# A change to a kernel

A Trainium2 kernel in Tile. Each change is traced through the code before it is run; then its result is given, and at the end why.

## The inputs

From the reference program:

~~~python
D_MODEL = 1024
BATCH = 1
SEQ = 512
DEPTH = 2
CHUNK = 64
Q_BLOCK = 128
HEAD_DIM = 64
D_MIX = D_MODEL
A_HEADS = 6
A_LEFT_CHUNKS = 8
A_REL_MAX = 128
A_NUM_REL = CHUNK + A_REL_MAX
B_HEADS = 5
IDX_HEADS = 8
IDX_DIM = 32
TOPK_MAX = 256
C_HEADS = 5
C_Q_RANK = 384
C_KV_RANK = 256
C_NOPE = 64
C_ROPE = 32
C_V = 64
D_FF = 2816
ROPE_THETA = 10000.0
EPS = 1e-6
NEG = -1e30
A_W = A_HEADS * HEAD_DIM
B_W = B_HEADS * HEAD_DIM
C_W = C_HEADS * C_V
IN_SIZES = (A_W, A_W, A_W, B_W, B_W, B_W, IDX_HEADS * IDX_DIM, IDX_DIM, IDX_HEADS,
            C_Q_RANK, C_KV_RANK, C_ROPE)
D_IN = 3 * A_W + 3 * B_W + IDX_HEADS * IDX_DIM + IDX_DIM + IDX_HEADS + C_Q_RANK + C_KV_RANK + C_ROPE
DEPTH_2 = 1
N_MEM = 256
FOX_HEADS = D_MODEL // HEAD_DIM
FOX_W = FOX_HEADS * HEAD_DIM
SB_HEADS = D_MODEL // HEAD_DIM
SB_W = SB_HEADS * HEAD_DIM
LRU_W = D_MODEL
LRU_BLOCKS = D_MODEL // HEAD_DIM
LRU_BW = LRU_W // LRU_BLOCKS
LRU_CONV = 4
LRU_C = 8.0
MEM_HEADS = 4
MEM_W = MEM_HEADS * MEM_HD
def setup_inputs(seed=0):
    out = dict(first_inputs(seed))
    for name, value in second_inputs(seed + 1).items():
        if name != "x":
            out[name + "_2"] = value
    return out
def setup_inputs(seed=0):
    import zlib
    import numpy as np
    out = dict(_drawn_inputs(seed))
    spreads = {}
    factors = {'ffn1_norm': 3.017,
     'mix_norm': 2.918,
     'a_rel_bias': 4.658,
     'c_q_norm': 8.0,
     'c_kv_norm': 8.0,
     'ffn2_norm': 3.848,
     'attn_norm_g_2': 6.161,
     'mem_norm_g_2': 8.0,
     'fox_q_norm_g_2': 8.0,
     'fox_k_norm_g_2': 8.0,
     'lru_conv_b_2': 4.781,
     'lru_b_a_2': 46.94,
     'lru_b_x_2': 40.879,
     'mem_q_norm_g_2': 8.0,
     'mem_k_norm_g_2': 8.0,
     'b_gate_2': 29.943,
     'ffn_norm_g_2': 14.202,
     'ffn_conv_b_2': 40.447}
    for name, (base, spread) in spreads.items():
        noise = np.random.default_rng([zlib.crc32(name.encode()), seed]).standard_normal(out[name].shape)
        drawn = base * np.exp(spread * noise) if base else spread * noise
        out[name] = __import__('jax').numpy.asarray(drawn.astype(out[name].dtype))
    for name, factor in factors.items():
        out[name] = (out[name] * factor).astype(out[name].dtype)
    return out
~~~

## The kernel

This version passes the check below. Parts that the changes do not touch are left out, as marked.

~~~python
import numpy as np
from contextlib import ExitStack
import concourse.bass as bass
import concourse.tile as tile
from concourse import mybir
import concourse._compat as _compat
def _warn_once_fixed(msg, *args, **kwargs):
    pass
_compat.warn_once_per_call_stack = _warn_once_fixed
_compat.log.warn_once_per_call_stack = _warn_once_fixed
FT = mybir.dt.float32
FR = mybir.dt.float32r
AF = mybir.ActivationFunctionType
OP = mybir.AluOpType
P = 128
S = 512
D = 1024
KD = 8
DFF = 2816
NF = 22
HALVES = ((0, 12), (12, 22))
DEPTH = 2
NEG = -1e30
EPS = 1e-6
A_H, B_H, C_H = 6, 5, 5
OFF = (0, 128, 384, 768)
SLOTS = {"hs": 8, "ys": 8, "qk": 4, "v": 4, "pt": 6}
PRM = {}
NPRM = 0
def _prm(name, n):
    global NPRM
    PRM[name] = NPRM
    NPRM += n
for _l in range(DEPTH):
    _prm(f"ffn1_{_l}", 8)
    _prm(f"mix_{_l}", 8)
    _prm(f"ffn2_{_l}", 8)
    _prm(f"cq_{_l}", 3)
    _prm(f"ckv_{_l}", 2)
_prm("final", 8)
for _n, _c in (("attn2", 8), ("memn", 8), ("ffnn2", 8), ("fqg", 1), ("fkg", 1), ("cw", 32), ("cb", 8), ("ba", 8),
               ("bx", 8), ("lam", 8), ("mqg", 2), ("mkg", 2), ("bg", 32), ("fcw", 66), ("fcb", 22), ("bf", 1)):
    _prm(_n, _c)
def _cols(W, cols):
    K = W.shape[0]
    return W[:, cols].reshape(K // P, P, len(cols)).transpose(1, 0, 2).reshape(P, -1)
def _tiles(W, n=P):
    K, N = W.shape
    return np.ascontiguousarray(
        W.reshape(K // P, P, N // n, n).transpose(2, 1, 0, 3).reshape(N // n, P, K // P * n))
def _down(W):
    out = []
    for a, b in HALVES:
        g = (b - a) // 2
        h = W[a * P:b * P].reshape(2, g, P, 8, P).transpose(3, 0, 2, 1, 4).reshape(16, P, g * P)
        out.append(np.ascontiguousarray(h))
    return out
def _rot_table(dim, rows):
    inv = (np.float32(10000.0) ** (-np.arange(0, dim, 2, dtype=np.float32) / np.float32(dim))).astype(np.float32)
    ang = (np.arange(S, dtype=np.float32)[None, :] * inv[:, None]).astype(np.float32)
    c, s = np.cos(ang).astype(np.float32), np.sin(ang).astype(np.float32)
    c = np.concatenate([c, c], 0)
    s = np.concatenate([-s, s], 0)
    r = rows // dim
    return np.tile(c, (r, 1)), np.tile(s, (r, 1))
def layout(i):
# ... lines 67 to 77 left out
    for n in ("fox_q_norm_g", "fox_k_norm_g"):
        pc.append(np.tile(j[n], 2)[:, None])
# ... lines 80 to 89 left out
    at = {"fq": 0, "fk": 1024, "fv": 2048, "ff": 3072, "lx": 3088, "lg": 4112, "sq": 5136, "sk": 6160, "sv": 7184,
          "mq": 8208}
# ... lines 92 to 112 left out
    for l in range(DEPTH):
# ... lines 114 to 139 left out
        o[f"wo_{l}"] = _tiles(i["w_out"][l])
        rel = np.clip(ar(P)[:, None] + 384 - ar(S)[None, :], -63, 128) + 63
        o[f"rel_{l}"] = np.ascontiguousarray(i["a_rel_bias"][l][:, rel])
    cb, sb = _rot_table(64, P)
# ... lines 144 to 148 left out
    fold[0:32] = np.tile(e, (1, 4))
    fold[32:64] = np.tile(e, (1, 4))
# ... lines 151 to 154 left out
class Build:
    def __init__(self, ctx, tc, I):
        self.tc, self.nc, self.I = tc, tc.nc, I
        nc = self.nc
        e = ctx.enter_context
        self.hlp = e(tc.tile_pool(name="hlp", bufs=1))
        self.wp = e(tc.tile_pool(name="wp", bufs=3))
        self.xp = e(tc.tile_pool(name="xp", bufs=1))
        self.fp = e(tc.tile_pool(name="fp", bufs=7))
        self.sp = e(tc.tile_pool(name="sp", bufs=2))
        self.cp = e(tc.tile_pool(name="cp", bufs=1))
        self.np_ = e(tc.tile_pool(name="np_", bufs=1))
        self.tp = e(tc.tile_pool(name="tp", bufs=12))
        self.pp = e(tc.tile_pool(name="pp", bufs=8, space=bass.MemoryType.PSUM))
        self.dp = e(tc.tile_pool(name="dp", bufs=1, space=bass.MemoryType.DRAM))
        self.prm = self.cp.tile([P, NPRM], FT, name="prm")
        nc.sync.dma_start(self.prm, I["prm"])
        self.cst = self.cp.tile([P, 2 * P], FT, name="cst")
        nc.sync.dma_start(self.cst, I["cst"])
        self.ident = self.cst[:, :P]
        self.ones = self.cp.tile([P, 1], FT, name="ones")
        nc.vector.memset(self.ones, 1.0)
        self.x = []
        self.wc = 0
        self.pend = []
    def hl(self, tag):
        return self.hlp.tile([P, 2, S], FR, name=tag, bufs=SLOTS[tag])
    def f(self):
        return self.fp.tile([P, S], FT, name="f")
    def mx(self):
        return self.xp.tile([P, S], FT, name="x", bufs=8)
    def ps(self):
        return self.pp.tile([P, S], FT, name="ps")
    def tiny(self, n=1):
        t = self.tp.tile([P, 8], FT, name="tiny")
        return t[:, :n]
    def g(self, name, k=0):
        c = PRM[name] + k
        return self.prm[:, c:c + 1]
    def load_x(self):
        for k in range(KD):
            t = self.mx()
            self.nc.sync.dma_start(t, self.I["xT"][k])
            self.x.append(t)
    def weights(self, ap, n):
        nc = self.nc
        raw = self.wp.tile([P, 1024], FT, name="raw", bufs=2)
        h = self.wp.tile([P, 1024], FR, name="wh", bufs=4)
        lo = self.wp.tile([P, 1024], FR, name="wl", bufs=4)
        nc.sync.dma_start(raw[:, :n], ap)
        nc.scalar.activation(h[:, :n], raw[:, :n], AF.Copy)
        self.wc += 1
        e = nc.vector if self.wc % 2 else nc.gpsimd
        e.tensor_sub(lo[:, :n], raw[:, :n], h[:, :n].bitcast(FT))
        return h, lo
    def split(self, dst, src, rows=slice(0, P), cols=slice(0, S), eng=None):
        nc = self.nc
        nc.scalar.activation(dst[rows, 0, cols], src, AF.Copy)
        (eng or nc.vector).tensor_sub(dst[rows, 1, cols], src, dst[rows, 0, cols].bitcast(FT))
    def mm3(self, out, wh, wl, xh, xl, start, stop):
        mm = self.nc.tensor.matmul
        mm(out, wh, xh, start=start, stop=False)
        mm(out, wh, xl, start=False, stop=False)
        mm(out, wl, xh, start=False, stop=stop)
    def proj(self, out, w, hs, off=0, m=P, stride=None, start=True, stop=True):
        wh, wl = w
        stride = stride or m
        n = len(hs)
        for k, h in enumerate(hs):
            c = slice(k * stride + off, k * stride + off + m)
            self.mm3(out, wh[:, c], wl[:, c], h[:, 0, :], h[:, 1, :], start and k == 0, stop and k == n - 1)
    def rstd(self, xs, d):
        nc = self.nc
        acc = None
        for k, x in enumerate(xs):
            q = self.f()
            nc.scalar.activation(q, x, AF.Square)
            if acc is None:
                acc = q
            else:
                nc.gpsimd.tensor_add(acc, acc, q)
        pt = self.ps()
        for t in range(4):
            nc.tensor.matmul(pt[:, t:t + 1], acc[:, t * P:(t + 1) * P], self.ones[:, 0:1], start=True, stop=True)
        m, y = self.tiny(4), self.np_.tile([P, 4], FT, name="rc", bufs=3)
        nc.vector.tensor_scalar(m, pt[:, 0:4], 1.0 / d, EPS, op0=OP.mult, op1=OP.add)
        self.rsqrt(y, m, 4)
        pb = self.ps()
        for t in range(4):
            nc.tensor.transpose(pb[:, t * P:(t + 1) * P], y[:, t:t + 1].to_broadcast([P, P]), self.ident)
        rb = self.np_.tile([P, S], FT, name="rb", bufs=2)
        nc.scalar.activation(rb, pb, AF.Copy)
        return rb, y
    def rsqrt(self, y, m, n):
        nc = self.nc
        e = self.tiny(n)
        nc.vector.memset(e, -0.5)
        nc.gpsimd.tensor_tensor(y, m, e, op=OP.pow)
        t = self.tiny(n)
        for _ in range(1):
            nc.vector.tensor_mul(t, y, y)
            nc.vector.tensor_mul(t, t, m)
            nc.vector.tensor_scalar(t, t, -0.5, 1.5, op0=OP.mult, op1=OP.add)
            nc.vector.tensor_mul(y, y, t)
    def scaled(self, x, g, tag="hs"):
        nc = self.nc
        t = self.hl(tag)
        nc.scalar.activation(t[:, 0, :], x, AF.Copy, scale=g)
        nc.vector.scalar_tensor_tensor(t[:, 1, :], x, g, t[:, 0, :].bitcast(FT), op0=OP.mult, op1=OP.subtract)
        return t
    def norm(self, name, spill=False):
        hs = [self.scaled(self.x[k], self.g(name, k)) for k in range(KD)]
        rb, rc = self.rstd(self.x, D)
        if spill:
            self.xd = self.dp.tile([KD, P, S], FT, name="xd", bufs=2)
            for k in range(KD):
                self.nc.sync.dma_start(self.xd[k], self.x[k])
        return hs, rb, rc
    def add_back(self, n, po):
        t = self.f()
        self.nc.sync.dma_start(t, self.xd[n])
        self.x[n] = self.mx()
        self.nc.vector.tensor_add(self.x[n], t, po)
    def hidden_tag(self, n):
        return "ys" if n < 8 else "qk" if n < 12 else "v" if n < 16 else "pt"
    def ffn(self, f, l):
        nc, I = self.nc, self.I
        hs, rb, _ = self.norm(f"ffn{f}_{l}")
        for half, (a, b) in enumerate(HALVES):
            hid = []
            for n in range(a, b):
# ... lines 286 to 296 left out
                nc.vector.tensor_mul(u, u, ga)
                t = self.hl(self.hidden_tag(n))
                self.split(t, u)
                hid.append(t)
            kg = (b - a) // 2
            wd = I[f"wd{f}{'ab'[half]}_{l}"]
            for n in range(KD):
                po = self.ps()
                for q in range(2):
                    w = self.weights(wd[2 * n + q], kg * P)
                    self.proj(po, w, hid[q * kg:(q + 1) * kg], start=q == 0, stop=q == 1)
                nc.vector.scalar_tensor_tensor(self.x[n], po, 0.5, self.x[n], op0=OP.mult, op1=OP.add)
    def head(self, q, k, rows, bias, v, sub, y, mask=None, tmp=None):
        nc = self.nc
        st = self.sp.tile([P, 1280], FT, name="st")
        for i in range(4):
            n = (i + 1) * P
            c = slice(OFF[i], OFF[i] + n)
            ps = self.ps()
            t = slice(i * P, (i + 1) * P)
            self.mm3(ps[:, :n], q[rows, 0, t], q[rows, 1, t], k[rows, 0, :n], k[rows, 1, :n], True,
                     mask is None)
            if mask is not None:
                nc.tensor.matmul(ps[:, t], self.idb, mask, start=False, stop=True)
            mn, sm = self.tiny(), self.tiny()
            nc.vector.tensor_tensor_reduce(st[:, c], ps[:, :n], bias(i), -1.0, 3e38, OP.add, OP.min, mn)
            nc.scalar.activation(st[:, c], st[:, c], AF.Exp, bias=mn, scale=-1.0, accum_out=sm)
            nc.vector.reciprocal(sm, sm)
            nc.gpsimd.tensor_scalar(st[:, c], st[:, c], sm, 0.0, op0=OP.mult, op1=OP.add)
        self.mix_values(st, v, sub, y, tmp)
    def stick(self, q, k, rows, v, sub, y, tmp):
        nc = self.nc
        st = self.sp.tile([P, 1280], FT, name="st")
        for i in range(4):
            n = (i + 1) * P
            ps = self.ps()
            t = slice(i * P, (i + 1) * P)
            self.mm3(ps[:, :n], q[rows, 0, t], q[rows, 1, t], k[rows, 0, :n], k[rows, 1, :n], True, False)
            nc.tensor.matmul(ps[:, t], self.idb, self.sbm, start=False, stop=True)
            r = self.f()
            o = OFF[i]
            nc.scalar.activation(r[:, :n], ps[:, :n], AF.Sigmoid, scale=-1.0)
            nc.scalar.activation(st[:, o:o + n], ps[:, :n], AF.Sigmoid)
            b = r[:, :n][:, ::-1]
            nc.vector.tensor_tensor_scan(b, b, b, 1.0, op0=OP.mult, op1=OP.min)
            nc.gpsimd.tensor_mul(st[:, o:o + n - 1], st[:, o:o + n - 1], r[:, 1:n])
        self.mix_values(st, v, sub, y, tmp)
    def mix_values(self, st, v, sub, y, tmp):
        nc = self.nc
        po = self.ps()
        for j in range(4):
            pt = self.ps()
            for i in range(j, 4):
                nc.tensor.transpose(pt[:, i * P:(i + 1) * P], st[:, OFF[i] + j * P:OFF[i] + (j + 1) * P], self.ident)
            w = self.hl("pt") if j != 3 else w1
            if j == 1:
                w1 = w
            c = slice(j * P, S)
            self.split(w, pt[:, c], cols=self.packed(j))
            self.pv(po, v, j, sub, w, c, j == 0, j == 3)
        self.fold(po, y, tmp)
    def packed(self, j):
        return slice(0, P) if j == 3 else slice(j * P, S)
    def vview(self, v):
        return v.rearrange("p a b -> p (a b)").rearrange("p (j h x d) -> p j h x d", j=4, h=2, x=2)
    def pv(self, po, v, j, sub, w, c, start, stop):
        va = v.rearrange("p a b -> p (a b)")
        o = j * 256 + sub * P
        b = self.packed(j)
        self.nc.tensor.matmul(po[:, c], va[:, o:o + P], w[:, 0, b], start=start, stop=False)
        self.nc.tensor.matmul(po[:, c], va[:, o:o + P], w[:, 1, b], start=False, stop=stop)
    def fold(self, po, y, tmp):
        t = self.f() if tmp is None else tmp
        self.nc.scalar.activation(t[0:64], po[64:128], AF.Copy)
        self.nc.vector.tensor_add(y, po[0:64], t[0:64])
    def values(self, ps, vs, t, rc, heads, off=0):
        nc = self.nc
        for p, v in enumerate(vs):
            nh = min(2, heads - 2 * p)
            src = ps[:, off + p * P:off + p * P + nh * 64].rearrange("p (h d) -> p h d", d=64)
            vv = self.vview(v)
            nc.scalar.activation(vv[:, t, :nh, 0, :], src, AF.Copy, scale=rc)
            nc.vector.scalar_tensor_tensor(vv[:, t, :nh, 1, :], src, rc, self.vview(v.bitcast(FT))[:, t, :nh, 0, :],
                                           op0=OP.mult, op1=OP.subtract)
    def tokens(self, hs, ws, wn, kg, n, done, nt=4):
        K = len(hs)
        for t in range(nt):
            out = self.ps()
            c = slice(t * P, (t + 1) * P)
            for k in range(K):
                wh, wl = ws[k // kg]
                o = (k % kg) * wn
                self.mm3(out[:, :n], hs[k][:, 0, c], hs[k][:, 1, c], wh[:, o:o + n], wl[:, o:o + n],
                         k == 0, k == K - 1)
            done(t, out)
    def rope(self, ps, rb, scale, tab, r, rows=slice(0, P), tag="qk", src=None):
        nc = self.nc
        f, g = self.f(), self.f()
        src = src or rows
        nc.vector.scalar_tensor_tensor(f[rows], ps[src], scale, rb[src], op0=OP.mult, op1=OP.mult)
        n = rows.stop
        for a in range(0, n, 2 * r):
# ... lines 399 to 405 left out
        return t
    def plain(self, ps, rb, scale):
        nc = self.nc
        f = self.f()
        nc.vector.scalar_tensor_tensor(f, ps, scale, rb, op0=OP.mult, op1=OP.mult)
        t = self.hl("qk")
        self.split(t, f, eng=nc.gpsimd)
        return t
    def table(self, k):
        t = self.mx()
        self.nc.sync.dma_start(t, self.I["tabs"][k])
        return t
    def out_tile(self, y):
        t = self.hl("ys")
        self.split(t, y, eng=self.nc.gpsimd)
        return t
    def mix(self, l):
        nc, I = self.nc, self.I
        hs, rb, rc = self.norm(f"mix_{l}", spill=True)
# ... lines 425 to 428 left out
        win = I[f"win_{l}"]
        def tile_of(n):
            w = self.weights(win[n], D)
            ps = self.ps()
            self.proj(ps, w, hs)
            return ps
        yslots = {}
        def yout(head):
            t, s = divmod(head, 2)
            if t // 2 not in yslots:
                yslots[t // 2] = self.hlp.tile([P, 2, S], FT, name="ys", bufs=SLOTS["ys"])
            return yslots[t // 2][64 * s:64 * s + 64, t % 2, :]
        qi = [self.rope(tile_of(n), rb, 1.0, (ci, si), 16, tag="pt") for n in range(2)]
        ps = tile_of(2)
        f = self.f()
        nc.vector.tensor_mul(f, ps, rb)
# ... lines 445 to 447 left out
        nc.tensor.matmul(pr[:96], self.cst[64:128, P:P + 96], f[64:128], start=True, stop=True)
        ki, kr = self.hl("pt"), self.mx()
        self.split(ki, pk)
        nc.scalar.activation(kr[64:96], pr[64:96], AF.Copy)
        wh, wl = self.weights(I[f"wiw_{l}"], 64)
        pw = self.ps()
        for t in range(4):
            c = slice(t * P, (t + 1) * P)
            for k in range(KD):
                self.mm3(pw[:, 8 * t:8 * t + 8], hs[k][:, 0, c], hs[k][:, 1, c], wh[:, 8 * k:8 * k + 8],
                         wl[:, 8 * k:8 * k + 8], k == 0, k == KD - 1)
        iw = self.np_.tile([P, 4, 16], FT, name="iw")[:, :, :8]
        for t in range(4):
            nc.vector.tensor_scalar(iw[:, t, :], pw[:, 8 * t:8 * t + 8], rc[:, t:t + 1], 0.0625, op0=OP.mult, op1=OP.mult)
        sel = [None] + [self.mx() for _ in range(3)]
        for i in range(1, 4):
            n = (i + 1) * P
            t = slice(i * P, (i + 1) * P)
            sc = sel[i][:, :n]
            for h in range(8):
                r = slice(32 * (h % 4), 32 * (h % 4) + 32)
                q = qi[h // 4]
                ps = self.ps()
                self.mm3(ps[:, :n], q[r, 0, t], q[r, 1, t], ki[r, 0, :n], ki[r, 1, :n], True, True)
                e = self.f()
                nc.scalar.activation(e[:, :n], ps[:, :n], AF.Relu)
                if h:
                    nc.vector.scalar_tensor_tensor(sc, e[:, :n], iw[:, i, h:h + 1], sc, op0=OP.mult, op1=OP.add)
                else:
                    nc.vector.tensor_scalar(sc, e[:, :n], iw[:, i, h:h + 1], None, op0=OP.mult)
            nc.vector.memset(sc[0:64, n - 64:n], NEG)
        lat = []
        for n in range(5):
            ps = tile_of(3 + n)
            f = self.f()
            nc.vector.tensor_mul(f, ps, rb)
            lat.append(f)
        cq = [self.scaled(lat[n], self.g(f"cq_{l}", n), "ys") for n in range(3)]
        ckv = [self.scaled(lat[3 + n], self.g(f"ckv_{l}", n), "ys") for n in range(2)]
        rq, _ = self.rstd(lat[:3], 384)
        rk, rkc = self.rstd(lat[3:], 256)
        mq = self.mx()
        nc.vector.tensor_scalar(mq[0:64], rq[0:64], 96.0 ** -0.5, None, op0=OP.mult)
        nc.vector.scalar_tensor_tensor(mq[64:128], rq[64:128], 96.0 ** -0.5, tk[64:128], op0=OP.mult, op1=OP.mult)
        wkn = self.weights(I[f"wukv_{l}"][0], 640)
        wv = self.weights(I[f"wukv_{l}"][1], 640)
        cv = [self.hl("v") for _ in range(3)]
        self.tokens(ckv, [wv], 320, 2, 320, lambda t, p: self.values(p, cv, t, rkc[:, t:t + 1], C_H))
        for p in range(3):
            m = P if p < 2 else 64
            pkn = self.ps()
            self.proj(pkn[:m], wkn, ckv, off=p * P, m=m, stride=320)
            for s in range(2 if p < 2 else 1):
                h = 2 * p + s
                k = self.hl("qk")
                f = self.f()
                a = slice(64 * s, 64 * s + 64)
                nc.vector.tensor_mul(f[0:64], pkn[a], rk[a])
                nc.sync.dma_start(f[64:96], kr[64:96])
                self.split(k, f[0:96], rows=slice(0, 96), eng=nc.gpsimd)
                w = self.weights(I[f"wuq_{l}"][h], 384)
                pq = self.ps()
                self.proj(pq, w, cq)
                f, g = self.f(), self.f()
                nc.vector.tensor_mul(f, pq, mq)
                nc.scalar.activation(g[64:96], f[96:128], AF.Copy)
                nc.vector.tensor_add(f[64:96], f[64:96], g[64:96])
                q = self.hl("qk")
                self.split(q, f[0:96], rows=slice(0, 96), eng=nc.gpsimd)
                self.head(q, k, slice(0, 96), lambda i: dmask[:, S - (i + 1) * P:], cv[p], s, yout(11 + h))
        wa = [self.weights(I[f"wav_{l}"][g], 768) for g in range(4)]
        av = [self.hl("ys") for _ in range(3)]
        self.tokens(hs, wa, 384, 2, 384, lambda t, p: self.values(p, av, t, rc[:, t:t + 1], A_H))
        for p in range(3):
            q = self.plain(tile_of(8 + 2 * p), rb, 0.125)
            k = self.plain(tile_of(9 + 2 * p), rb, 1.0)
            for s in range(2):
                bt = self.f()
                nc.sync.dma_start(bt, I[f"rel_{l}"][2 * p + s])
                nc.gpsimd.memset(bt[0:64, 448:512], NEG)
                self.head(q, k, slice(64 * s, 64 * s + 64), lambda i: bt[:, S - (i + 1) * P:], av[p], s, yout(2 * p + s))
        cb, sb = self.table(0), self.table(1)
        wb = [self.weights(I[f"wbv_{l}"][g], 640) for g in range(4)]
        bv = [self.hl("v") for _ in range(3)]
        self.tokens(hs, wb, 320, 2, 320, lambda t, p: self.values(p, bv, t, rc[:, t:t + 1], B_H))
        for i in range(1, 4):
            sc = sel[i][:, :(i + 1) * P]
            for _ in range(16):
                m8 = self.tiny(8)
                nc.vector.max(m8, sc)
                nc.vector.match_replace(sc, m8, sc, -3e38)
            nc.vector.tensor_scalar(sc, sc, -2e38, NEG, op0=OP.is_gt, op1=OP.mult)
        for p in range(3):
            r = slice(0, P if p < 2 else 64)
            psq = tile_of(14 + 2 * p)
            q = self.rope(psq, rb, 0.125, (cb, sb), 32, r)
            if p < 2:
                k = self.rope(tile_of(15 + 2 * p), rb, 1.0, (cb, sb), 32, r)
            else:
                k = self.rope(psq, rb, 1.0, (cb, sb), 32, r, src=slice(64, 128))
            for s in range(2 if p < 2 else 1):
                self.head(q, k, slice(64 * s, 64 * s + 64),
                          lambda i: sel[i][:, :(i + 1) * P] if i else dmask[:, 384:],
                          bv[p], s, yout(6 + 2 * p + s))
        ys = [self.hl("hs") for _ in range(KD)]
        order = (0, 1, 2, 6, 7, 3, 4, 5)
        for k in order:
            self.split(ys[k], yslots[k // 2][:, k % 2, :])
        po = {}
        w = {}
        def part(n, ks):
            if n not in po:
                w[n] = self.weights(I[f"wo_{l}"][n], D)
                po[n] = self.ps()
            for k in ks:
                c = slice(k * P, (k + 1) * P)
                self.mm3(po[n], w[n][0][:, c], w[n][1][:, c], ys[k][:, 0, :], ys[k][:, 1, :], k == 0, k == 5)
        for n in range(3):
            part(n, order[:-1])
# ... lines 567 to 572 left out
    def final(self):
        nc = self.nc
        rb, _ = self.rstd(self.x, D)
        for k in range(KD):
            nc.vector.scalar_tensor_tensor(self.x[k], self.x[k], self.g("final", k), rb, op0=OP.mult, op1=OP.mult)
    def consts2(self):
        nc = self.nc
        BF = mybir.dt.bfloat16
        c = self.cp
        self.bones = c.tile([P, 2], FT, name="bones")
# ... lines 583 to 585 left out
        self.idb = c.tile([P, P], BF, name="idb")
# ... lines 587 to 591 left out
        self.sbm = c.tile([P, P], BF, name="sbm")
# ... lines 593 to 596 left out
        self.fxm = c.tile([P, P], BF, name="fxm")
        nc.vector.tensor_copy(self.fxm, t[:, P:2 * P])
        self.lru_c = c.tile([P, 8], FT, name="lru_c")
        lam = self.prm[:, PRM["lam"]:PRM["lam"] + 8]
        e = self.tiny(8)
        nc.scalar.activation(e, lam, AF.Abs)
        nc.scalar.activation(e, e, AF.Exp, scale=-1.0)
        nc.scalar.activation(e, e, AF.Ln, bias=self.ones[:, 0:1])
        m = self.tiny(8)
        nc.vector.tensor_scalar(m, lam, -1.0, 0.0, op0=OP.mult, op1=OP.max)
        nc.vector.tensor_add(m, m, e)
        nc.vector.tensor_scalar(self.lru_c, m, -8.0, None, op0=OP.mult)
        self.gq8 = c.tile([P, 3], FT, name="gq8")
        nc.vector.tensor_scalar(self.gq8[:, 0:1], self.g("fqg"), 0.125, None, op0=OP.mult)
        nc.vector.tensor_scalar(self.gq8[:, 1:3], self.prm[:, PRM["mqg"]:PRM["mqg"] + 2], -0.0625, None, op0=OP.mult)
        self.mixed = [self.mx() for k in range(KD)]
    def col_rms(self, fs, sel, d, n):
        nc = self.nc
        nt = fs[0].shape[-1] // P
        pt = self.ps()
        acc = None
        for f in fs:
            q = self.f()[:, :nt * P]
            nc.scalar.activation(q, f, AF.Square)
            if acc is None:
                acc = q
            else:
                nc.gpsimd.tensor_add(acc, acc, q)
        for t in range(nt):
            nc.tensor.matmul(pt[:, n * t:n * t + n], acc[:, t * P:(t + 1) * P], sel, start=True, stop=True)
        m, y = self.tiny(nt * n), self.np_.tile([P, 8], FT, name="cr", bufs=4)[:, :nt * n]
        nc.vector.tensor_scalar(m, pt[:, :nt * n], 1.0 / d, EPS, op0=OP.mult, op1=OP.add)
        self.rsqrt(y, m, nt * n)
        return y
    def col_bcast(self, y, n, nt=4):
        nc = self.nc
        pb = self.ps()
        if n > 1:
            w = self.f()
            nc.vector.tensor_copy(w.rearrange("p (a d) -> p a d", d=P // n)[:, :nt * n],
                                  y.unsqueeze(2).to_broadcast([P, nt * n, P // n]))
        for t in range(nt):
            src = w[:, t * P:(t + 1) * P] if n > 1 else y[:, t:t + 1].to_broadcast([P, P])
            nc.tensor.transpose(pb[:, t * P:(t + 1) * P], src, self.ident)
        return pb
    def qknorm(self, ps, rb, gain):
        nc = self.nc
        f = self.f()
        nc.vector.tensor_mul(f, ps, rb)
        y = self.col_rms([f], self.bones, 64, 2)
        pb = self.col_bcast(y, 2)
        nc.vector.scalar_tensor_tensor(f, pb, gain, f, op0=OP.mult, op1=OP.mult)
        t = self.hl("qk")
        self.split(t, f, eng=nc.gpsimd)
        return t
    def vgroup(self, hs, name, grp, rc):
        w = [self.weights(self.I[name][2 * grp + q], 1024) for q in range(2)]
        vs = [self.hl("v") for _ in range(2)]
        self.tokens(hs, w, 256, 4, 256, lambda t, p: self.values(p, vs, t, rc[:, t:t + 1], 4))
        return vs
    def branch(self, n, ys, hs, rb):
        nc, I = self.nc, self.I
        for d in range(KD):
# ... lines 660 to 675 left out
    def conv(self, out, x, taps, b):
        nc = self.nc
        n = len(taps)
        nc.vector.tensor_scalar(out, x, taps[n - 1], b, op0=OP.mult, op1=OP.add)
        for d in range(1, n):
            nc.vector.scalar_tensor_tensor(out[:, d:], x[:, :S - d], taps[n - 1 - d], out[:, d:],
                                           op0=OP.mult, op1=OP.add)
    def ring(self, name, i):
        return self.rings[name][i % len(self.rings[name])]
    def fox(self, hs, rb, rc):
        nc, I = self.nc, self.I
# ... lines 687 to 703 left out
        dc = self.dp.tile([16, S], FT, name="dc")
        nc.sync.dma_start(dc, cum)
        fq = self.np_.tile([P, 4, 16], FT, name="iw")
        nc.scalar.activation(fq.rearrange("p a b -> p (a b)"), pq[:, :64], AF.Copy)
        ys = []
# ... lines 709 to 722 left out
                def bias(i):
                    t = self.ring("bt", i)
                    n = (i + 1) * P
                    nc.gpsimd.tensor_scalar(t[:, :n], fb[:, :n], -1.0, fq[:, i, h:h + 1], op0=OP.mult, op1=OP.add)
                    return t[:, :n]
# ... lines 728 to 731 left out
    def lru(self, hs, rb, rc):
        nc, I = self.nc, self.I
        wa = self.weights(I["w2la_"], D)
        wx = self.weights(I["w2lx_"], D)
        ys = []
        for d in range(KD):
# ... lines 738 to 771 left out
            nc.gpsimd.tensor_mul(v, v, u)
            nc.scalar.activation(v, v, AF.Tanh, scale=float(np.sqrt(2 / np.pi)))
            nc.vector.scalar_tensor_tensor(u, v, 1.0, u, op0=OP.add, op1=OP.mult)
            nc.vector.scalar_tensor_tensor(u, u, 0.5, xc, op0=OP.mult, op1=OP.mult)
            ys.append(self.out_tile(u))
        self.branch(1, ys, hs, rb)
    def sb(self, hs, rb, rc):
        nc, I = self.nc, self.I
        ys = []
        for p in range(8):
            if p % 2 == 0:
                vs = self.vgroup(hs, "w2sv", p // 2, rc)
            qk = []
            for nm, scale in (("w2sq", 0.125), ("w2sk", 1.0)):
                w = self.weights(I[nm][p], D)
                ps = self.ps()
                self.proj(ps, w, hs)
                qk.append(self.plain(ps, rb, scale))
            y = self.ring("y", p)
            for s in range(2):
                self.stick(qk[0], qk[1], slice(64 * s, 64 * s + 64), vs[p % 2], s, y[64 * s:64 * s + 64],
                           self.ring("fold", s))
            ys.append(self.out_tile(y))
        self.branch(2, ys, hs, rb)
    def memkv(self):
        nc, I = self.nc, self.I
        M = 256
        xs = []
        for k in range(0, KD, 2):
            t = self.f()
            nc.sync.dma_start(t.rearrange("p (a b) -> p a b", a=2), I["memT"][k:k + 2].rearrange("a p b -> p a b"))
            xs += [t[:, :M], t[:, M:]]
        hs = []
        for k in range(KD):
            if k % 2 == 0:
                t = self.hl("qk")
            o = slice((k % 2) * M, (k % 2) * M + M)
            g = self.g("memn", k)
            nc.scalar.activation(t[:, 0, o], xs[k], AF.Copy, scale=g)
            nc.vector.scalar_tensor_tensor(t[:, 1, o], xs[k], g, t[:, 0, o].bitcast(FT), op0=OP.mult, op1=OP.subtract)
            hs.append(t[:, :, o])
        y = self.col_rms(xs, self.ones[:, 0:1], D, 1)
        pb = self.col_bcast(y, 1, 2)
        rb = self.f()
        nc.scalar.activation(rb[:, :M], pb[:, :M], AF.Copy)
        mk = []
        for h in range(4):
            fs = []
            for d in range(2):
                w = self.weights(I["w2mk"][2 * h + d], D)
                ps = self.ps()
                self.proj(ps[:, :M], w, hs)
                f = self.f()[:, :M]
                nc.vector.tensor_mul(f, ps[:, :M], rb[:, :M])
                fs.append(f)
            yk = self.col_rms(fs, self.ones[:, 0:1], 256, 1)
            pb = self.col_bcast(yk, 1, 2)
            t = self.hl("v")
            for d in range(2):
                nc.vector.scalar_tensor_tensor(fs[d], pb[:, :M], self.g("mkg", d), fs[d], op0=OP.mult, op1=OP.mult)
                self.split(t, fs[d], cols=slice(d * M, d * M + M))
            mk.append(t)
        mv = []
        for c in range(2):
            ws = [self.weights(I["w2mv"][4 * c + g], 1024) for g in range(4)]
            ps = [self.ps() for _ in range(2)]
            for k in range(KD):
                wh, wl = ws[k // 2]
                o = slice((k % 2) * 512, (k % 2) * 512 + 512)
                for t in range(2):
                    a = slice(t * P, (t + 1) * P)
                    self.mm3(ps[t], hs[k][:, 0, a], hs[k][:, 1, a], wh[:, o], wl[:, o], k == 0, k == KD - 1)
            row = []
            for t in range(2):
                v = self.hl("pt")
                nc.scalar.activation(v[:, 0, :], ps[t], AF.Copy, scale=y[:, t:t + 1])
                nc.vector.scalar_tensor_tensor(v[:, 1, :], ps[t], y[:, t:t + 1], v[:, 0, :].bitcast(FT),
                                               op0=OP.mult, op1=OP.subtract)
                row.append(v)
            mv.append(row)
        self.mk, self.mv = mk, mv
    def mem(self, hs, rb, rc):
        nc, I = self.nc, self.I
        M = 256
        ys = []
        for h in range(4):
            fs = []
            for d in range(2):
                w = self.weights(I["w2mq"][2 * h + d], D)
# ... lines 861 to 863 left out
                nc.vector.tensor_mul(f, ps, rb)
                fs.append(f)
            yq = self.col_rms(fs, self.ones[:, 0:1], 256, 1)
            pb = self.col_bcast(yq, 1)
            qs = []
            for d in range(2):
                nc.vector.scalar_tensor_tensor(fs[d], pb, self.gq8[:, 1 + d:2 + d], fs[d], op0=OP.mult, op1=OP.mult)
                t = self.hl("qk")
                self.split(t, fs[d], eng=nc.gpsimd)
                qs.append(t)
            st = self.sp.tile([P, 1280], FT, name="st")
            for i in range(4):
                ps = self.ps()
                t = slice(i * P, (i + 1) * P)
                for d in range(2):
                    o = slice(d * M, d * M + M)
                    k = self.mk[h]
                    self.mm3(ps[:, :M], qs[d][:, 0, t], qs[d][:, 1, t], k[:, 0, o], k[:, 1, o], d == 0, d == 1)
                mn, sm = self.tiny(), self.tiny()
                nc.vector.tensor_reduce(mn, ps[:, :M], axis=mybir.AxisListType.X, op=OP.min)
                c = slice(i * M, i * M + M)
                nc.scalar.activation(st[:, c], ps[:, :M], AF.Exp, bias=mn, scale=-1.0, accum_out=sm)
                nc.vector.reciprocal(sm, sm)
                nc.gpsimd.tensor_scalar(st[:, c], st[:, c], sm, 0.0, op0=OP.mult, op1=OP.add)
            W = []
            for t in range(2):
                pt = self.ps()
                for i in range(4):
                    nc.tensor.transpose(pt[:, i * P:(i + 1) * P], st[:, i * M + t * P:i * M + (t + 1) * P], self.ident)
                w = self.hl("pt")
                self.split(w, pt)
                W.append(w)
            for d in range(2):
                po = self.ps()
                o = (h % 2) * M + d * P
                for t in range(2):
                    v = self.mv[h // 2][t]
                    self.mm3(po, v[:, 0, o:o + P], v[:, 1, o:o + P], W[t][:, 0, :], W[t][:, 1, :], t == 0, t == 1)
                y = self.hl("ys")
                self.split(y, po)
                ys.append(y)
        self.branch(3, ys, hs, rb)
    def block2(self, which="mem,fox,lru,sb", norm=False):
        nc = self.nc
# ... lines 908 to 910 left out
        self.md = self.dp.tile([KD, P, S], FT, name="md")
        if norm:
            self.final()
        hs, rb, rc = self.norm("attn2", spill=True)
        if "mem" in which:
            self.memkv()
        self.rings = {n: [self.mx() for _ in range(2)] for n in ("bt", "fb", "y", "fold")}
        for n in which:
            getattr(self, n)(hs, rb, rc)
        ms = []
        for k in range(KD):
            m = self.f()
            nc.sync.dma_start(m, self.md[k])
            t = self.hl("ys")
            self.split(t, m)
            ms.append(t)
# ... lines 927 to 932 left out
        nc, I = self.nc, self.I
        hs, rb, _ = self.norm("ffnn2")
# ... lines 935 to 961 left out
FULL = (("ffn", 1, 0), ("mix", 0), ("ffn", 2, 0), ("ffn", 1, 1), ("mix", 1), ("ffn", 2, 1), ("block2", "mem,fox,lru,sb", True),
        ("ffn2",))
def body(ctx, tc, I, O, stages=FULL):
    b = Build(ctx, tc, I)
    b.load_x()
    for st in stages:
        getattr(b, st[0])(*st[1:])
    for k in range(KD):
        tc.nc.sync.dma_start(O["out"][k], b.x[k])
def kernel(**inputs):
# ... lines 972 to 974 left out
    arrays, I = {}, {}
    for name, a in layout(inputs).items():
        arrays[f"in_{name}_dram"] = a
        I[name] = nc.dram_tensor(f"in_{name}_dram", a.shape, FT, kind="ExternalInput").ap()
    O = {"out": nc.dram_tensor("out_0_dram", (KD, P, S), FT, kind="ExternalOutput").ap()}
# ... lines 980 to 985 left out
~~~

## The check

Each version is built for the chip and then run in the instruction-level simulator with its race detector on. The run must end, and the outputs must be finite and agree with the reference within bounds. A version can fail by a data race, a semaphore race, a deadlock, NaN or inf, wrong values, a read of memory that it has not written, or a refusal by the build. The simulator fills memory that was never written with NaN and refuses most reads of bytes that still belong to an earlier tile. Tile gives a tile its slot at its first write; tiles of one tag take their slots in the order in which the code first writes them, while other ready work may be reordered; a deadlock over slots is found when the kernel is built.

## Change 1, to the kernel above

~~~diff
--- before.py
+++ after.py
@@ -24,6 +24,9 @@
 EPS = 1e-6
 A_H, B_H, C_H = 6, 5, 5
 OFF = (0, 128, 384, 768)
+BANKS = {"pd": 3, "pa": 4, "po": 1}
+TBUFS = {"tiny": 4, "ta": 6, "t8": 2}
+FBUFS = {"f": 5, "fa": 2}
 SLOTS = {"hs": 8, "ys": 8, "qk": 4, "v": 4, "pt": 6}
 PRM = {}
 NPRM = 0
@@ -164,8 +167,8 @@
         self.sp = e(tc.tile_pool(name="sp", bufs=2))
         self.cp = e(tc.tile_pool(name="cp", bufs=1))
         self.np_ = e(tc.tile_pool(name="np_", bufs=1))
-        self.tp = e(tc.tile_pool(name="tp", bufs=12))
-        self.pp = e(tc.tile_pool(name="pp", bufs=8, space=bass.MemoryType.PSUM))
+        self.tp = e(tc.tile_pool(name="tp", bufs=6))
+        self.pp = e(tc.tile_pool(name="pp", bufs=1, space=bass.MemoryType.PSUM))
         self.dp = e(tc.tile_pool(name="dp", bufs=1, space=bass.MemoryType.DRAM))
         self.prm = self.cp.tile([P, NPRM], FT, name="prm")
         nc.sync.dma_start(self.prm, I["prm"])
@@ -179,14 +182,14 @@
         self.pend = []
     def hl(self, tag):
         return self.hlp.tile([P, 2, S], FR, name=tag, bufs=SLOTS[tag])
-    def f(self):
-        return self.fp.tile([P, S], FT, name="f")
+    def f(self, tag="f"):
+        return self.fp.tile([P, S], FT, name=tag, bufs=FBUFS[tag])
     def mx(self):
         return self.xp.tile([P, S], FT, name="x", bufs=8)
-    def ps(self):
-        return self.pp.tile([P, S], FT, name="ps")
-    def tiny(self, n=1):
-        t = self.tp.tile([P, 8], FT, name="tiny")
+    def ps(self, tag="pd"):
+        return self.pp.tile([P, S], FT, name=tag, bufs=BANKS[tag])
+    def tiny(self, n=1, tag="tiny"):
+        t = self.tp.tile([P, 8], FT, name=tag, bufs=TBUFS[tag])
         return t[:, :n]
     def g(self, name, k=0):
         c = PRM[name] + k
@@ -226,13 +229,19 @@
     def rstd(self, xs, d):
         nc = self.nc
         acc = None
-        for k, x in enumerate(xs):
-            q = self.f()
-            nc.scalar.activation(q, x, AF.Square)
-            if acc is None:
-                acc = q
-            else:
-                nc.gpsimd.tensor_add(acc, acc, q)
+        for x in xs:
+            acc = self.square(acc, x)
+        return self.rstd_of(acc, d)
+    def square(self, acc, x):
+        nc = self.nc
+        q = self.f()[:, :x.shape[-1]]
+        nc.scalar.activation(q, x, AF.Square)
+        if acc is None:
+            return q
+        nc.gpsimd.tensor_add(acc, acc, q)
+        return acc
+    def rstd_of(self, acc, d):
+        nc = self.nc
         pt = self.ps()
         for t in range(4):
             nc.tensor.matmul(pt[:, t:t + 1], acc[:, t * P:(t + 1) * P], self.ones[:, 0:1], start=True, stop=True)
@@ -312,13 +321,13 @@
         for i in range(4):
             n = (i + 1) * P
             c = slice(OFF[i], OFF[i] + n)
-            ps = self.ps()
+            ps = self.ps("pa")
             t = slice(i * P, (i + 1) * P)
             self.mm3(ps[:, :n], q[rows, 0, t], q[rows, 1, t], k[rows, 0, :n], k[rows, 1, :n], True,
                      mask is None)
             if mask is not None:
                 nc.tensor.matmul(ps[:, t], self.idb, mask, start=False, stop=True)
-            mn, sm = self.tiny(), self.tiny()
+            mn, sm = self.tiny(1, "ta"), self.tiny(1, "ta")
             nc.vector.tensor_tensor_reduce(st[:, c], ps[:, :n], bias(i), -1.0, 3e38, OP.add, OP.min, mn)
             nc.scalar.activation(st[:, c], st[:, c], AF.Exp, bias=mn, scale=-1.0, accum_out=sm)
             nc.vector.reciprocal(sm, sm)
@@ -329,7 +338,7 @@
         st = self.sp.tile([P, 1280], FT, name="st")
         for i in range(4):
             n = (i + 1) * P
-            ps = self.ps()
+            ps = self.ps("pa")
             t = slice(i * P, (i + 1) * P)
             self.mm3(ps[:, :n], q[rows, 0, t], q[rows, 1, t], k[rows, 0, :n], k[rows, 1, :n], True, False)
             nc.tensor.matmul(ps[:, t], self.idb, self.sbm, start=False, stop=True)
@@ -343,9 +352,9 @@
         self.mix_values(st, v, sub, y, tmp)
     def mix_values(self, st, v, sub, y, tmp):
         nc = self.nc
-        po = self.ps()
+        po = self.ps("po")
         for j in range(4):
-            pt = self.ps()
+            pt = self.ps("pa")
             for i in range(j, 4):
                 nc.tensor.transpose(pt[:, i * P:(i + 1) * P], st[:, OFF[i] + j * P:OFF[i] + (j + 1) * P], self.ident)
             w = self.hl("pt") if j != 3 else w1
@@ -366,7 +375,7 @@
         self.nc.tensor.matmul(po[:, c], va[:, o:o + P], w[:, 0, b], start=start, stop=False)
         self.nc.tensor.matmul(po[:, c], va[:, o:o + P], w[:, 1, b], start=False, stop=stop)
     def fold(self, po, y, tmp):
-        t = self.f() if tmp is None else tmp
+        t = self.f("fa") if tmp is None else tmp
         self.nc.scalar.activation(t[0:64], po[64:128], AF.Copy)
         self.nc.vector.tensor_add(y, po[0:64], t[0:64])
     def values(self, ps, vs, t, rc, heads, off=0):
@@ -467,25 +476,30 @@
             for h in range(8):
                 r = slice(32 * (h % 4), 32 * (h % 4) + 32)
                 q = qi[h // 4]
-                ps = self.ps()
+                ps = self.ps("pa")
                 self.mm3(ps[:, :n], q[r, 0, t], q[r, 1, t], ki[r, 0, :n], ki[r, 1, :n], True, True)
-                e = self.f()
+                e = self.f("fa")
                 nc.scalar.activation(e[:, :n], ps[:, :n], AF.Relu)
                 if h:
                     nc.vector.scalar_tensor_tensor(sc, e[:, :n], iw[:, i, h:h + 1], sc, op0=OP.mult, op1=OP.add)
                 else:
                     nc.vector.tensor_scalar(sc, e[:, :n], iw[:, i, h:h + 1], None, op0=OP.mult)
             nc.vector.memset(sc[0:64, n - 64:n], NEG)
-        lat = []
-        for n in range(5):
-            ps = tile_of(3 + n)
+        cq, ckv = [], []
+        acc = None
+        for n in range(3):
             f = self.f()
-            nc.vector.tensor_mul(f, ps, rb)
-            lat.append(f)
-        cq = [self.scaled(lat[n], self.g(f"cq_{l}", n), "ys") for n in range(3)]
-        ckv = [self.scaled(lat[3 + n], self.g(f"ckv_{l}", n), "ys") for n in range(2)]
-        rq, _ = self.rstd(lat[:3], 384)
-        rk, rkc = self.rstd(lat[3:], 256)
+            nc.vector.tensor_mul(f, tile_of(3 + n), rb)
+            cq.append(self.scaled(f, self.g(f"cq_{l}", n), "ys"))
+            acc = self.square(acc, f)
+        rq, _ = self.rstd_of(acc, 384)
+        acc = None
+        for n in range(2):
+            f = self.f()
+            nc.vector.tensor_mul(f, tile_of(6 + n), rb)
+            ckv.append(self.scaled(f, self.g(f"ckv_{l}", n), "ys"))
+            acc = self.square(acc, f)
+        rk, rkc = self.rstd_of(acc, 256)
         mq = self.mx()
         nc.vector.tensor_scalar(mq[0:64], rq[0:64], 96.0 ** -0.5, None, op0=OP.mult)
         nc.vector.scalar_tensor_tensor(mq[64:128], rq[64:128], 96.0 ** -0.5, tk[64:128], op0=OP.mult, op1=OP.mult)
@@ -522,7 +536,7 @@
             q = self.plain(tile_of(8 + 2 * p), rb, 0.125)
             k = self.plain(tile_of(9 + 2 * p), rb, 1.0)
             for s in range(2):
-                bt = self.f()
+                bt = self.f("fa")
                 nc.sync.dma_start(bt, I[f"rel_{l}"][2 * p + s])
                 nc.gpsimd.memset(bt[0:64, 448:512], NEG)
                 self.head(q, k, slice(64 * s, 64 * s + 64), lambda i: bt[:, S - (i + 1) * P:], av[p], s, yout(2 * p + s))
@@ -533,7 +547,7 @@
         for i in range(1, 4):
             sc = sel[i][:, :(i + 1) * P]
             for _ in range(16):
-                m8 = self.tiny(8)
+                m8 = self.tiny(8, "t8")
                 nc.vector.max(m8, sc)
                 nc.vector.match_replace(sc, m8, sc, -3e38)
             nc.vector.tensor_scalar(sc, sc, -2e38, NEG, op0=OP.is_gt, op1=OP.mult)
@@ -611,17 +625,14 @@
         nc.vector.tensor_scalar(self.gq8[:, 1:3], self.prm[:, PRM["mqg"]:PRM["mqg"] + 2], -0.0625, None, op0=OP.mult)
         self.mixed = [self.mx() for k in range(KD)]
     def col_rms(self, fs, sel, d, n):
-        nc = self.nc
-        nt = fs[0].shape[-1] // P
-        pt = self.ps()
         acc = None
         for f in fs:
-            q = self.f()[:, :nt * P]
-            nc.scalar.activation(q, f, AF.Square)
-            if acc is None:
-                acc = q
-            else:
-                nc.gpsimd.tensor_add(acc, acc, q)
+            acc = self.square(acc, f)
+        return self.col_sum_rms(acc, sel, d, n)
+    def col_sum_rms(self, acc, sel, d, n):
+        nc = self.nc
+        nt = acc.shape[-1] // P
+        pt = self.ps()
         for t in range(nt):
             nc.tensor.matmul(pt[:, n * t:n * t + n], acc[:, t * P:(t + 1) * P], sel, start=True, stop=True)
         m, y = self.tiny(nt * n), self.np_.tile([P, 8], FT, name="cr", bufs=4)[:, :nt * n]
@@ -796,21 +807,21 @@
     def memkv(self):
         nc, I = self.nc, self.I
         M = 256
-        xs = []
+        hs, acc = [], None
         for k in range(0, KD, 2):
-            t = self.f()
-            nc.sync.dma_start(t.rearrange("p (a b) -> p a b", a=2), I["memT"][k:k + 2].rearrange("a p b -> p a b"))
-            xs += [t[:, :M], t[:, M:]]
-        hs = []
-        for k in range(KD):
-            if k % 2 == 0:
-                t = self.hl("qk")
-            o = slice((k % 2) * M, (k % 2) * M + M)
-            g = self.g("memn", k)
-            nc.scalar.activation(t[:, 0, o], xs[k], AF.Copy, scale=g)
-            nc.vector.scalar_tensor_tensor(t[:, 1, o], xs[k], g, t[:, 0, o].bitcast(FT), op0=OP.mult, op1=OP.subtract)
-            hs.append(t[:, :, o])
-        y = self.col_rms(xs, self.ones[:, 0:1], D, 1)
+            x = self.f()
+            nc.sync.dma_start(x.rearrange("p (a b) -> p a b", a=2), I["memT"][k:k + 2].rearrange("a p b -> p a b"))
+            t = self.hl("qk")
+            for a in range(2):
+                o = slice(a * M, a * M + M)
+                g = self.g("memn", k + a)
+                nc.scalar.activation(t[:, 0, o], x[:, o], AF.Copy, scale=g)
+                nc.vector.scalar_tensor_tensor(t[:, 1, o], x[:, o], g, t[:, 0, o].bitcast(FT),
+                                               op0=OP.mult, op1=OP.subtract)
+                hs.append(t[:, :, o])
+            acc = self.square(acc, x)
+        nc.gpsimd.tensor_add(acc[:, :M], acc[:, :M], acc[:, M:])
+        y = self.col_sum_rms(acc[:, :M], self.ones[:, 0:1], D, 1)
         pb = self.col_bcast(y, 1, 2)
         rb = self.f()
         nc.scalar.activation(rb[:, :M], pb[:, :M], AF.Copy)
@@ -873,13 +884,13 @@
                 qs.append(t)
             st = self.sp.tile([P, 1280], FT, name="st")
             for i in range(4):
-                ps = self.ps()
+                ps = self.ps("pa")
                 t = slice(i * P, (i + 1) * P)
                 for d in range(2):
                     o = slice(d * M, d * M + M)
                     k = self.mk[h]
                     self.mm3(ps[:, :M], qs[d][:, 0, t], qs[d][:, 1, t], k[:, 0, o], k[:, 1, o], d == 0, d == 1)
-                mn, sm = self.tiny(), self.tiny()
+                mn, sm = self.tiny(1, "ta"), self.tiny(1, "ta")
                 nc.vector.tensor_reduce(mn, ps[:, :M], axis=mybir.AxisListType.X, op=OP.min)
                 c = slice(i * M, i * M + M)
                 nc.scalar.activation(st[:, c], ps[:, :M], AF.Exp, bias=mn, scale=-1.0, accum_out=sm)
@@ -887,14 +898,14 @@
                 nc.gpsimd.tensor_scalar(st[:, c], st[:, c], sm, 0.0, op0=OP.mult, op1=OP.add)
             W = []
             for t in range(2):
-                pt = self.ps()
+                pt = self.ps("pa")
                 for i in range(4):
                     nc.tensor.transpose(pt[:, i * P:(i + 1) * P], st[:, i * M + t * P:i * M + (t + 1) * P], self.ident)
                 w = self.hl("pt")
                 self.split(w, pt)
                 W.append(w)
             for d in range(2):
-                po = self.ps()
+                po = self.ps("po")
                 o = (h % 2) * M + d * P
                 for t in range(2):
                     v = self.mv[h // 2][t]
~~~

### Trace

1. The diff in order:
 - New tables: `BANKS` (pd 3, pa 4, po 1), `TBUFS` (tiny 4, ta 6, t8 2), `FBUFS` (f 5, fa 2).
 - Pools: `tp` default 6, `pp` default 1. `f`, `ps` and `tiny` take a tag and pass `bufs` from the table.
 - `rstd` is split into `square` and `rstd_of`.
 - `head`, `stick`, `mix_values`, the indexer and `mem` use "pa"/"po" banks. `head` and `mem` use "ta".
 - `fold`, the indexer's `e` and `bt` use "fa".
 - The latent code becomes two loops, without `lat`. Top-k uses "t8".
 - `col_rms` is split. `memkv` squares each [P, 512] pair and then adds the halves.

2. Space. PSUM is 3+4+1 = 8 tiles of 512 fp32, each one 2 KiB bank, and the Trainium skill gives 8 banks per partition. `fp` holds 5+2 = 7 tiles as before, and `tp` holds 4+6+2 = 12 as before. SBUF does not grow. The lowered pool defaults are overridden by `bufs=BANKS[tag]` and `bufs=TBUFS[tag]`.

3. Method for slots. First writes of a tag follow code order. A stall therefore needs a point in the code where more tiles of one tag are still to be used than the tag has slots. Each tag is counted this way.

4. "pd", 3 slots.
 - `rstd_of`: `pt`, then `pb`; `pt` is last read by `tensor_scalar(m, pt...)`, so at most 2.
 - C heads: `pkn` lives over both values of s and `pq` is added, 2. `head` inside takes only pa and po.
 - B heads: `psq` dies in the first `rope` for p<2. For p=2 it is read by both ropes, 1.
 - `memkv`: `ps = [self.ps() for _ in range(2)]`, 2, with `pb` already copied to `rb`.
 - Indexer: `ps` is read into `f`, then `pk` and `pr`, then `pw`; at most 3 even if all are counted together.
 - Output projection: `for n in range(3): part(n, order[:-1])` opens po[0], po[1], po[2], exactly 3. Could a fourth bank be asked for while they wait for ys[5]? Between them only `weights` runs, which takes no PSUM, with 3 of its 4 `wh`/`wl` slots. ys[5] comes from head outputs written earlier, through pa and po. The loop that finishes the groups is in left-out lines 567-572; what is printed needs exactly 3.

5. "pa" and "po". In `head`, each of the four trips takes one pa tile, last read by `tensor_tensor_reduce`. In `mix_values` po is written by `pv` for j=0..3 while each `pt` (pa) dies in `split`, so 1 and 1. `fold` reads po twice and releases it before the next head's first `pv`. In `mem`, po for d=0 ends at `self.split(y, po)`, before d=1. In `mem` and the indexer pa again has one live tile. With a single po bank, heads wait for one another at `fold`, and that is only a delay.

6. "f", 5 slots, reduced from 7.
 - Latent loop, first trip: f and q, where q becomes acc. At n=1 and n=2: f, acc, q, 3. After `square`, f is dead. The second loop is the same with n=0,1.
 - C head: one f for k, dead at its split, then f and g, 2.
 - `memkv` loading: x, acc, q, 3. Old code kept four x tiles.
 - `memkv` keys: `rb` lives through all h, fs[0] and fs[1] live across `col_rms`, and acc and q are added: 5 at the second square. That is exactly 5 and fits. `col_bcast` with n=1 creates no `w`, and acc is dead by then.
 - `mem`: fs two, acc, q, 4. `qknorm`: f plus q, later f plus w, 2. `stick`: r, 1.
 - `lru`, `fox`, `branch`, `ffn` and `ffn2` take f in lines left out. `lru` shows u, v and xc together at its end, 3. Their full counts cannot be formed from the print.

7. "fa", 2 slots. A heads: bt is read by the reductions for i=0..3, then `fold` takes t; at most 2. Indexer: e is consumed by the next vector instruction, 1. When `tmp` is given, `fold` takes none.

8. Small tiles. `rstd_of` holds m while `rsqrt` takes e and t: 3 of 4. `col_sum_rms` is the same. `consts2` shows e and m, 2. "ta": mn and sm per trip, 2 of 6, so three trips may overlap. "t8": m8 is read by `match_replace` before the next `max` writes another, so 1 of 2.

9. "rb" has bufs=2, yet rb from `norm`, rq and rk seem alive together in `mix`. The old code had the same order: rq, rk, then `mq`, with rb read later. Lines 425-428, directly after `norm`, are left out. The new code writes rq and rk in that order with the same later reads, so the number alive at rk's first write is what it was in the version that passed. "rc" holds rc, rq's y and rkc, 3 of 3 even if all are counted together.

10. "ys" order: cq three, ckv two, then yout for heads 11 to 15 (two slots), 7 of 8. `scaled` allocates in the same sequence as before. "qk" in `memkv`: four tiles, one for each k step of 2, all held to the values loop; 4 of 4, also as before, and the key tiles go to "v".

11. Values of the latents. `cq[n]` is still the split of f·g and acc still sums f² over n=0..2 for 384 and n=0..1 for 256. `tile_of(6 + n)` matches the old `tile_of(3 + n)` at n=3,4. Does evaluating `tile_of` inside the call disturb anything? Its matmuls are emitted before the `tensor_mul`, and f is first written by that multiply.

12. Values in `memkv`. Chunks k and k+1 sit in x[:, :256] and x[:, 256:]. `square` gives [P, 512]; after four pairs acc[:, :M] holds the even chunks and acc[:, M:] the odd ones. `nc.gpsimd.tensor_add(acc[:, :M], acc[:, :M], acc[:, M:])` gives the sum over all 8. The output equals its first input exactly and is disjoint from the second; all are SBUF, which GpSimd may touch. Then nt = 256//128 = 2, and y[:, t] is divided by D as before. The gain `memn` uses k+a, matching the halves. Rounding order alone differs.

13. Shapes and uninitialised reads. `q = self.f()[:, :x.shape[-1]]` is 512 for whole tiles and 256 for the M slices; `square` writes that whole width before any add. Old `col_rms` already took `.shape[-1]` of a bare tile in `qknorm`. In `rstd_of` acc is 512 wide, covering the four slices. The half add reads columns 256-511, which every `square(acc, x)` wrote.

14. Races. All new sharing is between pool tiles, and Tile derives waits from tile accesses. No manual semaphore appears. Separate tags still give separate banks, so two live PSUM tiles do not share one.

15. Forecast: the printed counts fit, with three exact fits (pd 3 in `part`, f 5 in `memkv` keys, fa 2). The riskiest new access is the fifth f tile at the second square there, closed by `nc.gpsimd.tensor_add(acc, acc, q)`, the last use of q. If it fails, a slot deadlock from left-out uses of f or pd in `lru`, `fox` or `ffn2` is the likeliest kind. A pass is expected.

Verdict before the run: it passes the check (chance of passing: 85 in 100).

### Result

The version passed the check.

## Why change 1 passed

A near version deadlocked:

~~~text
DeadlockException: Deadlock detected!
Tile wh_3591 (needed by I-3594, InstActivation from kernel.py::208) is waiting for a slot of tag 'wh' (without tag= or offset=, a tile's tag is its name) of pool 'wp' (bufs=4); all of that tag's slots are held by wh_3286, wh_3292, wh_3366, wh_3475.
Tile f_3223 (needed by I-3224, InstActivation from kernel.py::234) is waiting for a slot of tag 'f' (without tag= or offset=, a tile's tag is its name) of pool 'fp' (bufs=5); all of that tag's slots are held by f_3074, f_3107, f_3140, f_3173, f_3206.
[cut]
~~~

From that version to this one (the hunks that bear on the fault; one other is left out):

~~~diff
--- before.py
+++ after.py
@@ -230,11 +230,17 @@
         nc = self.nc
         acc = None
-        for k, x in enumerate(xs):
-            q = self.f()
-            nc.scalar.activation(q, x, AF.Square)
-            if acc is None:
-                acc = q
-            else:
-                nc.gpsimd.tensor_add(acc, acc, q)
+        for x in xs:
+            acc = self.square(acc, x)
+        return self.rstd_of(acc, d)
+    def square(self, acc, x):
+        nc = self.nc
+        q = self.f()[:, :x.shape[-1]]
+        nc.scalar.activation(q, x, AF.Square)
+        if acc is None:
+            return q
+        nc.gpsimd.tensor_add(acc, acc, q)
+        return acc
+    def rstd_of(self, acc, d):
+        nc = self.nc
         pt = self.ps()
         for t in range(4):
@@ -480,14 +486,19 @@
                     nc.vector.tensor_scalar(sc, e[:, :n], iw[:, i, h:h + 1], None, op0=OP.mult)
             nc.vector.memset(sc[0:64, n - 64:n], NEG)
-        lat = []
-        for n in range(5):
-            ps = tile_of(3 + n)
+        cq, ckv = [], []
+        acc = None
+        for n in range(3):
             f = self.f()
-            nc.vector.tensor_mul(f, ps, rb)
-            lat.append(f)
-        cq = [self.scaled(lat[n], self.g(f"cq_{l}", n), "ys") for n in range(3)]
-        ckv = [self.scaled(lat[3 + n], self.g(f"ckv_{l}", n), "ys") for n in range(2)]
-        rq, _ = self.rstd(lat[:3], 384)
-        rk, rkc = self.rstd(lat[3:], 256)
+            nc.vector.tensor_mul(f, tile_of(3 + n), rb)
+            cq.append(self.scaled(f, self.g(f"cq_{l}", n), "ys"))
+            acc = self.square(acc, f)
+        rq, _ = self.rstd_of(acc, 384)
+        acc = None
+        for n in range(2):
+            f = self.f()
+            nc.vector.tensor_mul(f, tile_of(6 + n), rb)
+            ckv.append(self.scaled(f, self.g(f"ckv_{l}", n), "ys"))
+            acc = self.square(acc, f)
+        rk, rkc = self.rstd_of(acc, 256)
         mq = self.mx()
         nc.vector.tensor_scalar(mq[0:64], rq[0:64], 96.0 ** -0.5, None, op0=OP.mult)
@@ -800,19 +808,19 @@
         nc, I = self.nc, self.I
         M = 256
-        xs = []
+        hs, acc = [], None
         for k in range(0, KD, 2):
-            t = self.f()
-            nc.sync.dma_start(t.rearrange("p (a b) -> p a b", a=2), I["memT"][k:k + 2].rearrange("a p b -> p a b"))
-            xs += [t[:, :M], t[:, M:]]
-        hs = []
-        for k in range(KD):
-            if k % 2 == 0:
-                t = self.hl("qk")
-            o = slice((k % 2) * M, (k % 2) * M + M)
-            g = self.g("memn", k)
-            nc.scalar.activation(t[:, 0, o], xs[k], AF.Copy, scale=g)
-            nc.vector.scalar_tensor_tensor(t[:, 1, o], xs[k], g, t[:, 0, o].bitcast(FT), op0=OP.mult, op1=OP.subtract)
-            hs.append(t[:, :, o])
-        y = self.col_rms(xs, self.ones[:, 0:1], D, 1)
+            x = self.f()
+            nc.sync.dma_start(x.rearrange("p (a b) -> p a b", a=2), I["memT"][k:k + 2].rearrange("a p b -> p a b"))
+            t = self.hl("qk")
+            for a in range(2):
+                o = slice(a * M, a * M + M)
+                g = self.g("memn", k + a)
+                nc.scalar.activation(t[:, 0, o], x[:, o], AF.Copy, scale=g)
+                nc.vector.scalar_tensor_tensor(t[:, 1, o], x[:, o], g, t[:, 0, o].bitcast(FT),
+                                               op0=OP.mult, op1=OP.subtract)
+                hs.append(t[:, :, o])
+            acc = self.square(acc, x)
+        nc.gpsimd.tensor_add(acc[:, :M], acc[:, :M], acc[:, M:])
+        y = self.col_sum_rms(acc[:, :M], self.ones[:, 0:1], D, 1)
         pb = self.col_bcast(y, 1, 2)
         rb = self.f()
~~~

The tightest place the change had to fix is the `f` tag, cut to 5 slots. In the new latent loops each `f` is multiplied, scaled and squared within its own trip, ending at `acc = self.square(acc, f)`. At the second and third trips only `f`, `acc` and `q` are live: 3 of 5.

The near version shows what this prevents. It first filled `lat` with five tiles, and only then called `self.rstd(lat[:3], 384)`, whose `q = self.f()` wants a sixth. The message lists exactly five holders, f_3074 to f_3206, and f_3223 waiting in an `InstActivation` at line 234, which by the hunk header is `nc.scalar.activation(q, x, AF.Square)` in `rstd`. Each held tile still has its own Square to come, so none can be released. The waiting wh_3591 is likely downstream of that.

The rule comes from the message and the check's text: first writes of a tag go in code order, and a slot is free only when its tile's last use is over. In the original kernel the same code needed 6 of 7 slots: five latents and the first square, after which the first latent is free.

`memkv` had the same fault in wait: four kept tiles plus `acc` and `q` make 6 of 5 (not run, since the build stopped earlier). The new loop squares `x` inside each trip, so it holds 3, and `nc.gpsimd.tensor_add(acc[:, :M], acc[:, :M], acc[:, M:])` keeps the sum over all eight chunks.

On a chip. No chip run of this version is shown, and a pass in the simulator leaves that open.

The trace in hindsight. The forecast was right. Step 6 decided it: 3 tiles of `f` in the latent loops and in `memkv` loading, 5 in the `memkv` keys; these recount correctly.

Step 15 is false in "three exact fits": the trace's own steps also give `qk` "4 of 4" and `rc` "3 of 3", and `po` has one tile for one slot, so by its own counts there are at least six. Nor does `fa` need both slots at once: `bt` is last read by the reductions, before `fold` writes `t`. It placed the main risk in the key loop, which at 5 of 5 is the fullest `f` place printed in this version; the near version stopped at the latents, which this version no longer gathers. Step 4 is loose in "at most 3 even if all are counted together": `ps`, `pk`, `pr` and `pw` are four tiles, and the bound of 3 holds because `ps` is dead after `nc.vector.tensor_mul(f, ps, rb)`.

Step 6 on `lru`, `fox`, `branch`, `ffn` and `ffn2`, step 4 on the end of the output projection, and step 9 on `rb` rested on left-out lines. The pass settles that those slots suffice in the build.

To carry over. When a pool tag loses slots, count for each loop the tiles gathered in a list plus the scratch tiles needed before the first of them can be released. Here five latents plus one square exceeded 5 slots, and consuming each tile in its own trip brought the count to 3.
